# A change to a kernel

A Trainium2 kernel in raw Bass. Each change is traced through the code before it is run; then its result is given, and at the end why.

## The inputs

From the reference program:

~~~python
D_MODEL = 1024
BATCH = 1
SEQ = 1024
DEPTH = 1
D_MIX = D_MODEL
POOL_WIDTH = D_MIX // 4
POOL_WINDOWS = (2, 4, 8, 16)
N_POOL_GROUPS = len(POOL_WINDOWS)
POOL_GROUP_DIM = POOL_WIDTH // N_POOL_GROUPS
SSD_WIDTH = D_MIX - POOL_WIDTH
SSD_HEAD_DIM = 64
SSD_HEADS = SSD_WIDTH // SSD_HEAD_DIM
SSD_GROUPS = 4
SSD_HEADS_PER_GROUP = SSD_HEADS // SSD_GROUPS
SSD_STATE = 128
SSD_CONV = 4
SSD_CHUNK = 128
SSD_CONV_DIM = SSD_WIDTH + 2 * SSD_GROUPS * SSD_STATE
IN_PROJ_DIM = POOL_WIDTH + SSD_WIDTH + SSD_CONV_DIM + SSD_HEADS
N_EXPERT_GROUPS = 4
EXPERTS_PER_GROUP = 8
N_EXPERTS = N_EXPERT_GROUPS * EXPERTS_PER_GROUP
TOP_K = 2
EXPERT_FF = 512
MOE_BLOCK = 128
NORM_EPS = 1e-6
N_MIXERS = 4
HEAD_DIM = 64
N_Q_HEADS = D_MODEL // HEAD_DIM
N_KV_HEADS = 4
GQA_GROUP = N_Q_HEADS // N_KV_HEADS
ATTN_Q_DIM = N_Q_HEADS * HEAD_DIM
ATTN_KV_DIM = N_KV_HEADS * HEAD_DIM
ATTN_IN_DIM = ATTN_Q_DIM + 2 * ATTN_KV_DIM
SWA_WINDOW = 128
SWA_BLOCK = 128
MOBA_BLOCK = 256
def setup_inputs(seed=0):
    out = dict(first_inputs(seed))
    for name, value in second_inputs(seed + 1).items():
        if name != "x":
            out[name + "_2"] = value
    return out
def setup_inputs(seed=0):
    import zlib
    import numpy as np
    out = dict(_drawn_inputs(seed))
    spreads = {}
    factors = {'b_group': 6.06,
     'b_router': 4.984,
     'norm_mix_2': 5.799,
     'norm_ffn_2': 4.076,
     'swa_sinks_2': 31.464}
    for name, (base, spread) in spreads.items():
        noise = np.random.default_rng([zlib.crc32(name.encode()), seed]).standard_normal(out[name].shape)
        drawn = base * np.exp(spread * noise) if base else spread * noise
        out[name] = __import__('jax').numpy.asarray(drawn.astype(out[name].dtype))
    for name, factor in factors.items():
        out[name] = (out[name] * factor).astype(out[name].dtype)
    return out
~~~

## The kernel

This version passes the check below. Parts that the changes do not touch are left out, as marked.

~~~python
from contextlib import ExitStack, contextmanager
import concourse.bass as bass
from concourse import mybir
import numpy as np
ALU = mybir.AluOpType
ACT = mybir.ActivationFunctionType
AX = mybir.AxisListType
F32 = mybir.dt.float32
F32R = mybir.dt.float32r
I32 = mybir.dt.int32
P = 128
T = 1024
D = 1024
KT = D // P
NT = T // P
HALF = 512
# ... lines 17 to 19 left out
HEADS, HD, GROUPS, STATE = 12, 64, 4, 128
HPG = HEADS // GROUPS
CH = 128
NCH = T // CH
EG, EPG = 4, 8
NE = EG * EPG
FF = 512
TOK = 32
CT = P // TOK
EARLY = 3
NGRP = -(-(2 * T // TOK + NE - 1) // CT)
NTAB = NGRP * CT + CT
UT = KT + FF // P
NPAIR, RING, CODE = UT // 2, 17, 32
RING_AT = 6
IN_MIXER = 10
AHEAD = 6
FW, YW = FF // CT, D // CT
Q_HEADS, KV_HEADS = 16, 4
FFT = 2816 // P
# ... lines 40 to 68 left out
        self.sem = stage.sem("n_" + key)
# ... lines 70 to 110 left out
    def sb(self, name, shape, dt=F32):
        return self.ctx.enter_context(self.nc.sbuf_tensor(f"{self.name}_{name}", shape, dt))
    def ps(self, name, shape, dt=F32):
        return self.ctx.enter_context(self.nc.psum_tensor(f"{self.name}_{name}", shape, dt))
    def sem(self, name):
        self.sems.append(self.ctx.enter_context(self.nc.semaphore(f"{self.name}_{name}")))
        return self.sems[-1]
    def block(self):
        return self.nc.Block()
    def wait(self, eng, lane, name, i=None):
        count, per, trips = self.counts.get((self.name, lane.key, name), (CREDIT + 1, 0, 0))
        if trips and i is None:
            i = trips - 1
        eng.wait_ge(lane.sem, count + per * i if trips and per else count)
# ... lines 125 to 127 left out
        self.sem = {n: st.sem("s_" + n) for names in owner.values() for n in names}
# ... lines 129 to 135 left out
    def wait(self, e, name, step):
        e.wait_ge(self.sem[name], step + (self.lead + 1))
class Gemm:
    def __init__(self, st, kt=KT, psum=True, given=None, name="w"):
        self.st = st
# ... lines 141 to 157 left out
        raw, hi, lo = (x[:, b, 0:kt * P] for x in (self.raw, self.hi, self.lo))
# ... lines 159 to 179 left out
    def mult(self, pe, i, base, b, xh, xl, kt=KT, hs=(0, HALF), before=None, to=None):
# ... lines 181 to 198 left out
    def __init__(self, st, name, per=1):
        self.sem, self.per = st.sem("p_" + name), per
# ... lines 201 to 204 left out
    def wait(self, e, q, n=1):
        i, c = q
        at = self.per * (c + 2) + n
        e.wait_ge(self.sem, at if i is None else 2 * self.per * i + at)
# ... lines 209 to 215 left out
class Kernel:
# ... lines 217 to 227 left out
    def build(self, upto=None):
        nc = self.nc
        with ExitStack() as ctx:
            sb = lambda n, s, d=F32: ctx.enter_context(nc.sbuf_tensor(n, s, d))
# ... lines 232 to 237 left out
            x_at = nc.sbuf_base - 4 * KT * T
            self.s_xout = ctx.enter_context(nc.semaphore("x_out"))
            self.xt_dram = nc.dram_tensor("xt_scratch", (P, KT, T), F32).ap()
            self.acs_dram = nc.dram_tensor("acs_scratch", (NCH, HEADS, CH), F32).ap()
            self.h_dram = nc.dram_tensor("h_scratch", (T, D), F32).ap()
# ... lines 243 to 245 left out
            self.y_dram = nc.dram_tensor("y_scratch", (NGRP * P, D), F32).ap()
            with nc.sbuf_tensor("xh_mix", [P, KT, T], F32R) as self.xh, nc.sbuf_tensor("xl_mix", [P, KT, T], F32R) as self.xl:
                self.mixer_in()
                self.ssd()
                self.s_spill = ctx.enter_context(nc.semaphore("x_spilled"))
                self.weights = self.stage("moew")
# ... lines 252 to 257 stand in the diff
                self.weights.sb("room", [P, FF // P // 2 + RING, 2 * D])
                self.wup = self.places[:, 0:KT // 2, :].rearrange("p a (b d) -> p (a b) d", b=2)
                self.wdown = self.places[:, KT // 2:NPAIR, :].rearrange("p a (b d) -> p (a b) d", b=2)
                self.xg, self.idx = self.weights.sb("xg", [P, D]), self.weights.sb("idx", [P, 1], I32)
                self.s_idx, self.s_g = self.weights.sem("idx"), self.weights.sem("gathered")
                self.gate2 = self.weights.sb("gate2", [P, YW])
# ... lines 264 to 273 left out
    def const(self, name, rows=P):
        at = CONSTS[name]
        if at.start >= NEARLY:
            return self.late[0:rows, at.start - NEARLY:at.stop - NEARLY]
        return self.consts[0:rows, at]
    def rstd(self, st, sq_sum, total, rstd, name="rstd", after=None):
        def pe(e):
            after(e)
            for h in range(0, T, HALF):
                m = e.matmul(total[:, h:h + HALF], self.const("ones"), sq_sum[:, h:h + HALF], start=True, stop=True)
            st.pe(m, name + "_sum")
# ... lines 285 to 289 left out
        def act(e):
            st.wait(e, st.dve, name + "_inv")
            st.act(e.activation(rstd[:, :], rstd[:, :], ACT.Sqrt), name)
# ... lines 293 to 314 left out
        def act(e):
            if shift is not None:
                st.wait(e, st.dve, "mod")
            for k in range(KT):
                st.wait(e, st.dve, f"scaled{k}")
                if shift is None:
                    st.act(e.activation(self.xh[:, k, :], tmp[:, k % 4, :], ACT.Copy), f"hi{k}")
                else:
                    st.act(e.activation(self.xh[:, k, :], tmp[:, k % 4, :], ACT.Identity, bias=shift[:, k:k + 1]), f"hi{k}")
        def pool(e):
            for k in range(1, KT, 2) if shift is None else ():
                lo(e, k)
        return dve, act, pool
    def sum_squares(self, st, sq, acc, ready, each=lambda e, k: None):
        def act(e):
            ready(e)
            for k in range(KT):
                if k >= 2:
                    st.wait(e, st.dve, f"sq_added{k - 2}")
                each(e, k)
                st.act(e.activation(sq[:, k % 2, :], self.x[:, k, :], ACT.Square), f"sq{k}")
# ... lines 336 to 344 left out
    def modulation(self, st, wa, silu_c, s_wa, first, trips, per=3):
# ... lines 346 to 350 left out
        def dve(e, i):
            for k in range(per):
                e.wait_ge(s_wa[k], 16 * i + 16)
                e.scalar_tensor_tensor(wa[k], wa[k], 1.0, silu_c[:, :], ALU.mult, ALU.mult,
                                       accum_out=self.mod[:, bass.ds(per * i + (first + k), 1)]).then_inc(s_ada, 1)
# ... lines 356 to 364 left out
    def mixer_in(self):
# ... lines 366 to 368 left out
        PAD, NB, WA = 16, 4, 5
# ... lines 370 to 373 left out
        order = [t for k in range(KT) for t in (KT + k, k)] + [2 * KT, 2 * KT + 1, 46, 47]
        with self.stage("in") as st:
            g = Gemm(st)
            raw = st.sb("raw", [P, 2, PAD + T])
# ... lines 378 to 405 left out
            with st.block() as blk:
                @blk.sync
                def _(e):
                    def tokens(t):
                        e.dma_start(xtok[:, t, :], ins["x"][t]).then_inc(s_x[t], 16)
                    def ada(n):
                        if n >= WA:
                            e.wait_ge(s_first_ada, n - WA + 1)
                        e.dma_start(first_wa[:, n % WA, :], ins["w_ada"][order[n]]).then_inc(s_first_wa[n % WA], 16)
# ... lines 415 to 462 left out
                def _(e):
# ... lines 464 to 507 left out
                    ident = self.consts[0:HEADS, 0:HEADS]
# ... lines 509 to 638 left out
                def _(e):
# ... lines 640 to 644 left out
                    ones = slice(KT, 2 * KT)
# ... lines 646 to 649 left out
                    def ada(n):
                        e.wait_ge(s_first_wa[n % WA], 16 * (n // WA) + 16)
                        e.scalar_tensor_tensor(first_wa[:, n % WA, :], first_wa[:, n % WA, :], 1.0, silu_c, ALU.mult, ALU.mult,
                                               accum_out=self.mod[:, order[n]:order[n] + 1]).then_inc(s_first_ada, 1)
                    def inverse(q):
                        c = slice(NB * q, NB * q + NB)
                        st.wait(e, st.act, f"sq{NB * q + NB - 1}")
# ... lines 657 to 661 left out
                        st.dve(e.tensor_tensor(diag[q].rearrange("p (t n) -> p t n", n=P), self.const("ident").unsqueeze(1).to_broadcast([P, NB, P]),
                                               root[:, NB * q:NB * q + NB].unsqueeze(2).to_broadcast([P, NB, P]), ALU.mult), f"diag{q}")
# ... lines 664 to 716 left out
                    e.wait_ge(s_first_ada, len(order))
# ... lines 718 to 760 left out
                    for j in range(POOL_T):
# ... lines 762 to 774 left out
                        for half, src in ((0, s), (1, r)):
                            rows = slice(64 * half, 64 * half + 64)
# ... lines 777 to 788 left out
    def ssd(self):
# ... lines 790 to 793 left out
        with self.stage("ssd") as st:
# ... lines 795 to 807 left out
            s_row = [st.sem(f"row{b}") for b in range(3)]
# ... lines 809 to 823 left out
            with st.block() as blk:
                @blk.sync
                def _(e):
                    for c in range(NCH):
                        row = self.acs_dram[c].rearrange("h t -> (h t)").unsqueeze(0).to_broadcast([P, HEADS * CH])
                        if c >= 3:
                            wait(e, "y", c - 3)
                        e.dma_start(ce[c % 3], row).then_inc(s_row[c % 3], 16)
# ... lines 832 to 835 left out
                        if c == 3:
                            e.wait_ge(s_zeros, 1)
                            with e.Fori(2 * T // P, NGRP) as i:
                                e.dma_start(self.y_dram[bass.ds(i * P, P), :].rearrange("p (a d) -> p a d", a=2), zeros.unsqueeze(1).to_broadcast([P, 2, HALF])).then_inc(s_fill, 16)
# ... lines 840 to 844 left out
                def _(e):
                    steps.start(e, "pool")
                    d_skip = self.cols[:, COLS["d_skip"]]
                    e.tensor_tensor(skip[:, :, :], self.const("ident").unsqueeze(1).to_broadcast([P, SSD_T, P]),
                                    d_skip.unsqueeze(2).to_broadcast([P, SSD_T, P]), ALU.mult).then_inc(s_skip, 1)
# ... lines 850 to 908 left out
                def _(e):
                    steps.start(e, "act")
                    e.preload_act_table(ACT.Exp)
                    def exps(c):
                        b, row = c % 2, ce[c % 3]
# ... lines 914 to 991 left out
    def mixer_out(self):
# ... lines 993 to 995 left out
        with self.stage("mixout") as st:
# ... lines 997 to 1010 left out
            with st.block() as blk:
# ... lines 1012 to 1039 left out
                        st.pool(e.tensor_scalar(wide[:, k, :], self.const("ones"), shift[:, k:k + 1], None, ALU.mult), "wide")
# ... lines 1041 to 1045 left out
                def _(e):
# ... lines 1047 to 1055 left out
                    def spread(j):
                        if j:
                            st.wait(e, st.dve, f"normed1{j - 1}")
                        for q in range(2):
                            for h in range(2):
                                rows = slice(64 * h + 32 * q, 64 * h + 32 * q + 32)
# ... lines 1062 to 1160 left out
    def tables(self, sb):
        self.slots = sb("slots", [P, 2 * NT], I32)
        self.gates = sb("gates", [P, 2 * NT])
        self.expert_of = sb("expert_of", [P, NTAB], I32)
        self.copied_at, self.order = sb("copied_at", [P, NE], I32), sb("order", [P, NE], I32)
        self.groups = sb("groups", [P, 1], I32)
        self.rows = sb("rows", [P, NGRP + 2], I32)
        self.w_route, self.b_route = sb("w_route", [P, KT, EG + NE]), sb("b_route", [P, EG + NE])
        self.lg = self.w_route[:, :, :].rearrange("p k r -> p (k r)")
    def route(self):
# ... lines 1171 to 1187 stand in the diff
                if name not in W and n >= P and taken["at"] + n <= FF // P * D:
                    W[name] = spare[:, taken["at"]:taken["at"] + n]
                    taken["at"] += n
                elif name not in W:
                    W[name] = st.sb(name, [P, n])
                a = W[name][:, 0:n]
                if len(shape) == 2:
                    return a.rearrange("p (a b) -> p a b", b=shape[1])
# ... lines 1196 to 1205 stand in the diff
                def _(e):
                    e.dma_start(self.late[:, :], ins["consts"][:, NEARLY:NCONST]).then_inc(s_late, 16)
# ... lines 1208 to 1215 stand in the diff
                            st.wait(e, st.dve, "order")
                            o_reg = e.value_load(self.order[0:1, EARLY:EARLY + 1], min_val=0, max_val=NE - 1)
                        e.wait_ge(self.s_w[p], 16 * o)
                        e.dma_start(self.raw[:, at, :], self.expert_pair(o if o < EARLY else o_reg, p)).then_inc(self.s_w[p], 16)
                    e.wait_ge(self.s_spill, 16 * KT)
# ... lines 1221 to 1228 stand in the diff
                    for t in range(NT):
                        m = e.matmul(small[:, t:t + 1], self.acc_sq[:, t * P:(t + 1) * P], self.const("ones")[:, 0:1], start=True, stop=True)
                    st.pe(m, "sums")
                    def turn(t):
                        if t >= 2:
                            st.wait(e, st.act, f"htok{t - 2}")
                        for k in range(KT):
                            m = e.transpose(turned[t % 2][:, k * P:(k + 1) * P], x[:, k, t * P:(t + 1) * P], self.const("ident"))
                        st.pe(m, f"turned{t}")
                    for t in range(6):
                        turn(t)
                    st.wait(e, st.pool, "diag")
                    for j in range(CT):
# ... lines 1242 to 1251 stand in the diff
                    e.matmul(queue[:, 0:NE], units_p, at_p, start=True, stop=True)
# ... lines 1253 to 1268 stand in the diff
                    e.preload_act_table(ACT.Sqrt)
                    st.wait(e, st.dve, "inv")
                    st.act(e.activation(root[:, :], root[:, :], ACT.Sqrt), "root")
# ... lines 1272 to 1282 stand in the diff
                    st.act(e.activation(e_exp, e_exp, ACT.Exp), "e_exp")
                    e.wait_ge(self.s_spill, 16 * KT)
                    for p in range(NPAIR):
                        if p == KT // 2:
                            st.wait(e, st.pe, "rows")
# ... lines 1288 to 1290 left out
                def _(e):
                    dve = st.dve
                    dve.start(e)
                    def do(ins, name=None):
                        dve(ins, name)
                        dve.settle()
                    def over(a, *shape):
                        return a.to_broadcast([P, *shape])
                    iota8 = self.const("iota8")
                    def first_largest(v, n, onehot, most):
                        eq, low = buf(f"eq{n}", NT, n), buf("low", NT)
                        do(e.tensor_reduce(most, v, AX.X, ALU.max))
                        do(e.tensor_tensor(eq, v, over(most.unsqueeze(2), NT, n), ALU.is_equal))
                        do(e.scalar_tensor_tensor(eq, eq, -64.0, over(iota8[:, 0:n].unsqueeze(1), NT, n), ALU.mult, ALU.add))
                        do(e.tensor_reduce(low, eq, AX.X, ALU.min))
                        do(e.tensor_tensor(onehot, eq, over(low.unsqueeze(2), NT, n), ALU.is_equal))
                    PADS = NE // 2
                    run = [buf(f"run{b}", PADS + NE) for b in range(2)]
                    for b in range(2):
                        do(e.memset(run[b][:, 0:PADS], 0.0))
                    e.wait_ge(s_late, 16)
                    st.wait(e, st.pe, "sums")
                    do(e.tensor_scalar(root[:, :], small[:, 0:NT], 1.0 / D, EPS, ALU.mult, ALU.add))
                    do(e.reciprocal(root[:, :], root[:, :]), "inv")
                    st.wait(e, st.act, "root")
                    do(e.tensor_tensor(lg, lg, over(root[:, :].unsqueeze(2), NT, R), ALU.mult))
                    do(e.tensor_tensor(lg, lg, over(self.b_route[:, :].unsqueeze(1), NT, R), ALU.add))
                    g_one, g_most = buf("g_one", NT, EG), buf("g_most", NT)
                    first_largest(lg[:, :, 0:EG], EG, g_one, g_most)
                    do(e.tensor_tensor(g_exp, lg[:, :, 0:EG], over(g_most.unsqueeze(2), NT, EG), ALU.subtract), "g_arg")
                    el = lg[:, :, EG:].rearrange("p t (g x) -> p t g x", g=EG)
                    prod, within = buf("prod", NT, EG, EPG), buf("within", NT, EPG)
                    g_wide = over(g_one.unsqueeze(3), NT, EG, EPG)
                    do(e.tensor_tensor(prod, el, g_wide, ALU.mult))
                    do(e.tensor_reduce(within, prod.rearrange("p t g x -> p t x g"), AX.X, ALU.add))
                    one, most = [buf(f"one{k}", NT, EPG) for k in range(2)], [buf(f"most{k}", NT) for k in range(2)]
# ... lines 1327 to 1329 left out
                    do(e.tensor_tensor(e_exp, most[1], most[0], ALU.subtract), "e_arg")
                    hot = [buf(f"hot{k}", NT, EG, EPG) for k in range(2)]
                    for k in range(2):
# ... lines 1333 to 1347 stand in the diff
                    do(e.scalar_tensor_tensor(key, cnt, float(NE), self.const("prio"), ALU.mult, ALU.add))
                    do(e.tensor_tensor(cut, key[0:NE, :], ident_p, ALU.mult))
                    do(e.tensor_reduce(own, cut, AX.X, ALU.add))
                    do(e.tensor_scalar(cut, key[0:NE, :], own, None, ALU.is_gt))
                    do(e.tensor_reduce(more, cut, AX.X, ALU.add))
                    do(e.tensor_scalar(at_p, self.const("rank_at", rows=NE), more, None, ALU.is_equal))
                    do(e.tensor_scalar(nb, cnt, 1.0 / TOK, (TOK - 1) / (2.0 * TOK), ALU.mult, ALU.add))
                    do(e.tensor_scalar(nb, nb, ROUND, -ROUND, ALU.add, ALU.add))
                    do(e.tensor_tensor(cut, nb[0:NE, :], ident_p, ALU.mult))
                    do(e.tensor_reduce(units, cut, AX.X, ALU.add))
                    do(e.tensor_scalar(units_p, self.const("ones", rows=NE), units, None, ALU.mult), "at")
                    st.wait(e, st.pe, "queue")
                    do(e.tensor_copy(run[0][:, PADS:], queue[:, 0:NE]))
# ... lines 1361 to 1363 left out
                    end, start = run[1][:, PADS:], buf("start", NE)
                    do(e.tensor_tensor(start, end, queue[:, 0:NE], ALU.subtract))
# ... lines 1366 to 1377 stand in the diff
                    do(e.tensor_scalar(blocks, blocks, ROUND, -ROUND, ALU.add, ALU.add))
                    do(e.scalar_tensor_tensor(in_block, blocks, -float(P), slot, ALU.mult, ALU.add))
# ... lines 1380 to 1391 stand in the diff
                    do(e.tensor_scalar(first, first, 1.0, None, ALU.max))
                    do(e.tensor_copy(self.copied_at[:, :], first))
                    begun, ng = buf("begun", NGRP), buf("ng", 1)
                    do(e.tensor_tensor(begun, over(end[:, NE - 1:NE], NGRP), self.const("group_steps"), ALU.is_gt))
# ... lines 1396 to 1405 stand in the diff
                    do(e.tensor_scalar(turns, turns, ROUND, -ROUND, ALU.add, ALU.add))
                    do(e.tensor_scalar(ring, row, float(NPAIR), float(NPAIR + RING_AT), ALU.mult, ALU.add))
                    do(e.scalar_tensor_tensor(ring, turns, -float(RING), ring, ALU.mult, ALU.add))
                    do(e.tensor_tensor(ring, ring, changed, ALU.mult))
                    do(e.scalar_tensor_tensor(ring, row, float(CODE), ring, ALU.mult, ALU.add))
                    do(e.tensor_copy(self.expert_of[0:1, :], ring))
                    psum_, den = buf("g_sum", NT), buf("den", NT)
                    st.wait(e, st.act, "g_exp")
                    do(e.tensor_reduce(psum_, g_exp, AX.X, ALU.add))
# ... lines 1415 to 1419 left out
    def place(self, o, p):
        return (NPAIR * o + p + RING_AT) % RING
    def expert_pair(self, x, p):
        src, n = (self.ins["w13"], p) if p < KT // 2 else (self.ins["w2"], p - KT // 2)
        return src[x, n] if isinstance(x, int) else src[bass.ds(x, 1), n].rearrange("o p d -> (o p) d")
    def experts(self):
        raw, s_w = self.raw, self.s_w
# ... lines 1427 to 1429 left out
        with self.stage("moe") as st:
            wup, wdown = self.wup, self.wdown
            xg, idx, s_idx, s_g = self.xg, self.idx, self.s_idx, self.s_g
# ... lines 1433 to 1446 left out
            expert = lambda e, v: e.value_load(self.expert_of[0:1, bass.ds(v, 1)], min_val=0, max_val=CODE * NE - 1)
# ... lines 1448 to 1450 left out
            flat = lambda w, t, n: w[:, t:t + n, :].rearrange("p t d -> p (t d)")
            rows = lambda j: slice(TOK * j, TOK * (j + 1))
# ... lines 1453 to 1462 left out
            def copy_down(e, k, v, o):
                t, n = DOWN[k]
                e.wait_ge(s_w[t // 2], o // CODE * 16 + 16)
                e.wait_ge(s_downfree, FF // P * v + (t - KT + n))
# ... lines 1467 to 1498 left out
            with st.block() as blk:
                @blk.sync
                def _(e):
# ... lines 1502 to 1510 left out
                    source = e.value_load(self.order[0:1, EARLY:EARLY + 1], min_val=0, max_val=NE - 1)
                    load(EARLY, NPAIR - 1, 0, copied(1), source)
                    with e.Fori(1, NE - 3) as i:
                        gone = copied(i)
                        source = e.value_load(self.order[0:1, bass.ds(i + 3, 1)], min_val=0, max_val=NE - 1)
# ... lines 1516 to 1530 left out
                def _(e):
                    def gather(g):
                        e.nop(nofuse=True)
                        e.tensor_copy(idx[:, :], self.rows[:, g:g + 1] if isinstance(g, int) else self.rows[:, bass.ds(g, 1)]).then_inc(s_idx, 1)
                        e.wait_ge(s_idx, g + 1)
# ... lines 1536 to 1542 stand in the diff
                    gather(1)
                    e.wait_ge(s_g, 32)
                    e.wait_ge(s_xturn, 2)
                    gather(2)
                    with e.Fori(0, NGRP - 1) as i:
                        with e.If(i + 1 < n):
                            e.wait_ge(s_g, 16 * i + 48)
                            e.wait_ge(s_xturn, i + 3)
                            gather(i + 3)
                    e.wait_ge(s_g, 16 * n + 32)
                @blk.tensor
                def _(e):
                    n = ngroups(e)
                    e.sem_inc(s_upfree, KT)
                    e.sem_inc(s_downfree, FF // P)
                    def turn_x(g):
                        e.wait_ge(s_g, 16 * g + 16)
                        for k in range(KT):
                            m = e.transpose(xturn[:, k * P:(k + 1) * P], xg[:, k * P:(k + 1) * P], self.const("ident"))
# ... lines 1562 to 1642 left out
                def _(e):
# ... lines 1644 to 1649 left out
                    def turn_a(v):
                        e.wait_ge(s_act, v + 1)
                        e.wait_ge(s_downfree, FF // P * v + FF // P)
                        e.nop(nofuse=True)
                        e.transpose(at[:, :], act_[:, :]).then_inc(s_at, 1)
                    def y_out(v, u, g):
                        e.wait_ge(s_downfree, FF // P * v + 2 * (FF // P))
# ... lines 1657 to 1660 left out
                        b = g % 2 if isinstance(g, int) else bass.ds(g % 2, 1)
                        to = ysb[:, b, u, :] if isinstance(g, int) else ysb[:, b, u, :].rearrange("p o c -> p (o c)")
                        e.tensor_tensor(to, yp[u % 2][:, 0:YW], self.gate2[:, :], ALU.mult).then_inc(s_yout, 1)
                    def group(g, unit, first=False):
                        x = {} if first else {-1: expert(e, unit(-1))}
                        for u in range(CT):
# ... lines 1667 to 1671 left out
                            if u == 0:
                                x[1] = expert(e, unit(u + 1))
                            if u >= 2 or not first:
                                y_out(unit(u - 2), (u - 2) % CT, g if u >= 2 else g - 1)
                            def more():
                                if u == 0:
                                    x[0] = expert(e, unit(u))
                                if u < CT - 1:
                                    x[u + 2] = expert(e, unit(u + 2))
                            if u == 0 and not first:
                                copy_x_last(e, g)
# ... lines 1683 to 1691 stand in the diff
                            group(i + 1, lambda u: CT * i + (CT + u))
                    gated(CT * n + (CT - 1), CT - 1)
                    turn_a(CT * n + (CT - 1))
                    copy_down(e, "dve", CT * n + (CT - 1), final)
                    y_out(CT * n + (CT - 2), CT - 2, n)
                    y_out(CT * n + (CT - 1), CT - 1, n)
    def middle(self):
# ... lines 1699 to 1701 left out
        HT = NT // 2
# ... lines 1703 to 1707 left out
        with self.stage("mid") as st:
            g = Gemm(st, psum=False)
            g.acc = [st.ps(f"acc{b}", [P, HALF]) for b in range(2)]
            later = [st.sb(f"y{k}", [P, 2, D]) for k in range(2)]
            ys = lambda k, n: self.qkv[:, QKV - 2 * HT + 2 * n + k, :] if n < HT else later[k][:, n % 2, :]
            rows = [self.acc_sq[:, :].rearrange("p (r t) -> p r t", r=2), st.sb("rows1", [P, 2, HALF])]
            weigh = self.w_route[:, :, 0:TOK]
            squared = [sq[:, 0, :], sq[:, 1, :], rows[1][:, :, :].rearrange("p r t -> p (r t)"), self.acc_sq[:, :]]
            squared += [*squared[0:3], ys(0, NT - 1)]
            small, root, fold = st.sb("small", [P, 2, 2 * HT]), st.sb("root", [P, 2, 2 * HT]), st.sb("fold", [P, KT])
# ... lines 1718 to 1721 left out
            s_g = [st.sem(f"g{n}") for n in range(NT)]
# ... lines 1723 to 1726 left out
            with st.block() as blk:
# ... lines 1728 to 1739 left out
                def _(e):
                    def gather(n):
                        if n >= HT + 2:
                            st.wait(e, st.pe, f"turned{n - 2}")
                        for k in range(2):
                            at = n + NT * k
                            e.indirect_dma_start(out=ys(k, n), out_offset=None, in_=self.y_dram,
                                                 in_offset=bass.IndirectOffsetOnAxis(ap=self.slots[:, at:at + 1], axis=0)).then_inc(s_g[n], 16)
# ... lines 1748 to 1824 left out
                def _(e):
                    st.act.start(e)
                    e.preload_act_table(ACT.Sqrt)
                    def scale(n):
                        e.wait_ge(s_g[n], 32)
# ... lines 1830 to 1845 left out
                    def row(h, r):
# ... lines 1847 to 1871 left out
                def _(e):
# ... lines 1873 to 1893 left out
                    def squares(h):
# ... lines 1895 to 1899 left out
                        both = chunks(diag[:, 0, :])[:, :, 0::TOK // 2].rearrange("p c r -> p r c")
# ... lines 1901 to 1918 left out
                            st.dve(e.tensor_scalar(diag[:, t, :], self.const("ident"), root[:, h, at:at + 1], None, ALU.mult), f"diag{h}{r}")
                    def evict(h, j):
                        g.ready(e, j // 2, QKV * h, j % 2)
                        if j == 0:
                            st.wait(e, st.act, f"rows{h}1")
                        g.empty(e.tensor_tensor(self.qkv[:, j, half(h)], g.acc[j % 2][:, :], rows[h][:, 1, :], ALU.mult))
                    def renorm(h, k):
                        if k == 0:
                            st.wait(e, st.act, f"rows{h}0")
# ... lines 1928 to 1964 left out
    def attention(self):
# ... lines 1966 to 1968 left out
        with self.stage("att") as st:
# ... lines 1970 to 1973 left out
            small = lambda name: st.sb(name, [P, KV_HEADS, G4])
# ... lines 1975 to 1995 left out
            def both(u):
                return [(j, 4 * (u // 2) + j) for j in (2 * (u % 2), 2 * (u % 2) + 1)]
            with st.block() as blk:
# ... lines 1999 to 2077 left out
                def _(e):
# ... lines 2079 to 2089 left out
                    def even(u):
                        wait(e, "turned", both(u)[0][1])
# ... lines 2092 to 2112 left out
                def _(e):
# ... lines 2114 to 2125 left out
                    def shift(u):
                        wait(e, "scored", both(u)[1][1])
# ... lines 2128 to 2136 left out
                    def odd(u):
                        wait(e, "turned", both(u)[1][1])
# ... lines 2139 to 2178 left out
    def tail(self):
# ... lines 2180 to 2183 left out
        with self.ff as st:
# ... lines 2185 to 2220 left out
            prod, w_hi, w_lo, summed = (PerPair(st, n, k) for n, k in (("product", 7), ("w_hi", 7), ("w_lo", 7), ("summed", 4)))
# ... lines 2222 to 2232 left out
            with st.block() as blk:
                @blk.sync
                def _(e):
# ... lines 2236 to 2303 left out
                    def load_block(n, b):
                        prod.wait(e, Q((NPR, NPR + FF_DOWN)[n] - 1), b + 1)
# ... lines 2306 to 2340 left out
                    for k in range(FF_LAST):
                        prod.wait(e, LASTD, 2 if k < K2 else 4)
# ... lines 2343 to 2351 left out
                def _(e):
# ... lines 2353 to 2371 left out
                    prod.wait(e, LASTD, 2)
                    gd.split(e, 0, 0, 0, kt=FF_LAST)
                    prod.wait(e, LASTD, 4)
# ... lines 2375 to 2379 left out
                def _(e):
# ... lines 2381 to 2453 left out
                    for c in range(NPR, NPR + NDN):
                        q, d = Q(c), Q(c - NPR)
                        before = pair_at(d, -2)
                        for p in range(7):
# ... lines 2458 to 2461 left out
                            else:
                                drained.wait(e, *{0: (before, 7), 1: (before, 6), 2: (d, 1), 3: (before, 4), 4: (d, 3), 5: (d, 2), 6: (d, 5)}[p])
# ... lines 2464 to 2505 left out
                def _(e):
# ... lines 2507 to 2511 left out
                    def high(q, p, after=True):
                        if after:
                            prod.wait(e, pair_at(q, -1), p + 1)
# ... lines 2515 to 2519 left out
                    def keep(q, s, n):
                        prod.wait(e, q, n + 1)
# ... lines 2522 to 2559 left out
                    prod.wait(e, q0, 1)
# ... lines 2561 to 2565 left out
                    prod.wait(e, q0, 2)
                    keep_as(q0, 0, 1)
                    prod.wait(e, q0, 3)
# ... lines 2569 to 2577 left out
                    prod.wait(e, q1, 1)
# ... lines 2579 to 2582 left out
                    prod.wait(e, q1, 2)
# ... lines 2584 to 2588 left out
                    prod.wait(e, q1, 3)
                    step.wait(e, q0, 2)
                    keep_as(q1, 1, 2)
                    prod.wait(e, q1, 1)
# ... lines 2593 to 2680 left out
                def _(e):
# ... lines 2682 to 2752 left out
                    def corner(q, s):
                        prod.wait(e, q, 5)
# ... lines 2755 to 2759 left out
                    def gate_sum(q, s, h):
                        t = (t0, t1)[h][s]
                        prod.wait(e, q, 4 if h == 0 else 6)
# ... lines 2763 to 2769 left out
                    def times_up(q, s, h, n, made=lambda q: prod.wait(e, q, 7)):
# ... lines 2771 to 2788 left out
                    st.dve(e.tensor_tensor(diag, self.const("ident").unsqueeze(1).to_broadcast([P, NT, P]),
                                           rt[:, :].unsqueeze(2).to_broadcast([P, NT, P]), ALU.mult), "diag")
# ... lines 2791 to 2794 left out
                    for h in range(2):
                        by_root(q0, 0, h, lambda: silu.wait(e, q0, h + 1), step)
                        times_up(q0, 0, h, h + 3, lambda q: prod.wait(e, q1, 1))
# ... lines 2798 to 2839 left out
                    def drain(q, p):
                        d, (ja, jb) = down_pair(q), down_tiles(q)
                        j, h = ((ja, 0), (jb, 1), (ja, 1), (ja, 0), (jb, 1), (ja, 1), (jb, 0))[p]
                        prod.wait(e, q, p + 1)
# ... lines 2844 to 2913 left out
def layout(a):
# ... lines 2915 to 2966 left out
    rows = down.reshape(FFT, P, D)
# ... lines 2968 to 3003 left out
~~~

## The check

Each version is built for the chip and then run in the instruction-level simulator with its race detector on. The run must end, and the outputs must be finite and agree with the reference within bounds. A version can fail by a data race, a semaphore race, a deadlock, NaN or inf, wrong values, a read of memory that it has not written, or a refusal by the build. The simulator fills memory that was never written with NaN and refuses most reads of bytes that still belong to an earlier tile.

## Change 1, to the kernel above

~~~diff
--- before.py
+++ after.py
@@ -252,6 +252,7 @@
                 self.s_w = [self.weights.sem(f"w{p}") for p in range(UT // 2)]
                 self.s_copied = [self.weights.sem(f"copied{p}") for p in range(NPAIR)]
                 self.places = nc.alloc_sbuf_tensor_at("places", [P, NPAIR + RING, 2 * D], F32, offset=x_at)
+                self.hot_r = nc.alloc_sbuf_tensor_at("hot_r", [P, FF // P * D], F32R, offset=x_at + 4 * KT * D)
                 self.raw = self.places[:, NPAIR:, :]
                 self.mixer_out()
             with self.weights:
@@ -1171,17 +1172,20 @@
         ins, nc, x = self.ins, self.nc, self.x
         R, NB = EG + NE, NGRP + 2
         with self.stage("route") as st:
-            HTOK = RING_AT - NT // 2
-            htok = lambda t: self.raw[:, HTOK + t // 2, t % 2 * D:(t % 2 + 1) * D]
+            HBUF = 4
+            HTOK = RING_AT - HBUF // 2
+            htok = lambda t: self.raw[:, HTOK + t % HBUF // 2, t % 2 * D:(t % 2 + 1) * D]
             root = st.sb("root", [P, NT])
             self.late, s_late = st.sb("late", [P, NCONST - NEARLY]), st.sem("late")
             spare = self.wdown.rearrange("p t d -> p (t d)")
-            one_p = spare[:, 0:2 * NT * P].rearrange("p (n t) -> p n t", t=P)
             taken = {"at": 2 * NT * P}
             turned = [st.ps(f"turned{b}", [P, D]) for b in range(2)]
+            exact = st.sb("exact", [P, 2, P], F32R)
+            ones_r, before_r = exact[:, 0, :], exact[:, 1, :]
             ranks, small, queue, wide2 = (st.ps(n, [P, HALF]) for n in ("ranks", "small", "queue", "wide2"))
             diag = self.xg
-            s_h = st.sem("h")
+            s_h = [st.sem(f"h{b}") for b in range(HBUF)]
+            stored = 16 * (NT // HBUF)
             W = {}
             def buf(name, *shape):
                 n = int(np.prod(shape))
@@ -1196,10 +1200,14 @@
                 if len(shape) == 3:
                     return a.rearrange("p (a b c) -> p a b c", b=shape[1], c=shape[2])
                 return a
-            both, one_g = buf("both", NT * NE), buf("one_g", 2 * NT, NB)
+            one_p_r = self.hot_r[:, 0:2 * NT * P].rearrange("p (n t) -> p n t", t=P)
+            both = self.hot_r[:, taken["at"]:taken["at"] + NT * NE]
+            taken["at"] += NT * NE
+            one_g_r = self.hot_r[:, taken["at"]:taken["at"] + 2 * NT * NB].rearrange("p (n t) -> p n t", t=NB)
+            one_g = buf("one_g", 2 * NT, NB)
             g_exp, e_exp = buf("g_exp", NT, EG), buf("e_exp", NT)
             expert = buf("expert", 1)
-            units_p, at_p, start_p = buf("units_p", P)[0:NE, :], buf("at_p", NE)[0:NE, :], buf("start_p", NE)[0:NE, :]
+            units_p, at_p, start_p = buf("units_p", P)[0:NE, :], buf("at_p", NE)[0:NE, :], st.sb("start_p", [P, NE], F32R)[0:NE, :]
             lg = self.lg.rearrange("p (t r) -> p t r", r=R)
             with st.block() as blk:
                 @blk.sync
@@ -1208,8 +1216,9 @@
                     for n in range(IN_MIXER, RING + AHEAD):
                         o, p = n // NPAIR, n % NPAIR
                         at = self.place(o, p)
-                        if at == HTOK:
-                            e.wait_ge(s_h, 16 * NT)
+                        if HTOK <= at < RING_AT:
+                            for b in range(2):
+                                e.wait_ge(s_h[2 * (at - HTOK) + b], stored)
                         if n >= RING:
                             e.wait_ge(self.s_copied[n - RING], 2)
                         if (o, p) == (EARLY, 0):
@@ -1221,8 +1230,19 @@
                 @blk.gpsimd
                 def _(e):
                     st.pool.start(e)
+                    e.wait_ge(s_late, 16)
+                    st.pool(e.tensor_copy(ones_r, self.const("ones")))
+                    st.pool(e.tensor_copy(before_r, self.const("before")), "exact")
                     for k in range(KT):
                         st.pool(e.tensor_scalar(diag[:, k * P:(k + 1) * P], self.const("ident"), self.mod[:, 40 + k:41 + k], None, ALU.mult), "diag")
+                    for b in range(HBUF):
+                        e.wait_ge(s_h[b], stored)
+                    st.wait(e, st.pe, "gate2")
+                    st.wait(e, st.dve, "rows")
+                    e.tensor_copy(self.idx[:, :], self.rows[:, 0:1]).then_inc(self.s_idx, 1)
+                    e.wait_ge(self.s_idx, 1)
+                    e.indirect_dma_start(out=self.xg[:, :], out_offset=None, in_=self.h_dram,
+                                         in_offset=bass.IndirectOffsetOnAxis(ap=self.idx[:, 0:1], axis=0)).then_inc(self.s_g, 16)
                 @blk.tensor
                 def _(e):
                     st.pe.start(e)
@@ -1242,10 +1262,15 @@
                         m = e.matmul(wide2[TOK * j:TOK * (j + 1), 0:YW], self.const("ones")[:, 0:TOK], diag[:, YW * j:YW * (j + 1)],
                                      start=True, stop=True, tile_position=(0, TOK * j))
                     st.pe(m, "gate2")
+                    st.wait(e, st.pool, "exact")
                     st.wait(e, st.dve, "chosen")
-                    e.matmul(ranks[:, 0:NT * NE], self.const("before"), both, start=True, stop=True)
-                    m = e.matmul(ranks[:, NT * NE:2 * NT * NE], self.const("ones"), both, start=True, stop=True)
-                    st.pe(m, "ranked")
+                    m = e.matmul(small[:, NT * NE:2 * NT * NE], ones_r, both, start=True, stop=True)
+                    st.pe(m, "totals")
+                    e.matmul(ranks[:, 0:NT * NE], before_r, both, start=True, stop=False, skip_group_check=True)
+                    for t in range(NT - 1):
+                        one_tile = both[:, t * NE:(t + 1) * NE].unsqueeze(1).to_broadcast([P, NT - 1 - t, NE])
+                        m = e.matmul(ranks[:, (t + 1) * NE:NT * NE].rearrange("p (t x) -> p t x", x=NE), ones_r, one_tile,
+                                     start=False, stop=False, skip_group_check=True)
                     for t in range(6, NT):
                         turn(t)
                     st.wait(e, st.dve, "at")
@@ -1253,16 +1278,18 @@
                     m = e.matmul(queue[0:1, NE:2 * NE], self.const("tokid", rows=NE)[:, 0:1], at_p, start=True, stop=True)
                     st.pe(m, "queue")
                     st.wait(e, st.dve, "start")
-                    m = e.matmul(queue[:, 2 * NE:3 * NE], self.const("ones", rows=NE), start_p, start=True, stop=True)
+                    m = e.matmul(ranks[:, 0:NT * NE].rearrange("p (t x) -> p t x", x=NE), ones_r[0:NE, :],
+                                 start_p.unsqueeze(1).to_broadcast([NE, NT, NE]), start=False, stop=True, skip_group_check=True)
                     st.pe(m, "starts")
+                    st.wait(e, st.act, "gate2")
+                    st.wait(e, st.dve, "expert")
+                    m = e.matmul(wide2[0:1, YW:YW + P], expert, self.const("ident"), start=True, stop=True)
+                    st.pe(m, "expert_row")
                     for n in range(2 * NT):
                         if n % NT == 0:
                             st.wait(e, st.dve, f"one_p{n // NT}")
-                        m = e.matmul(small[:, NT:NT + NB], one_p[:, n, :], one_g[:, n, :], start=(n == 0), stop=(n == 2 * NT - 1))
+                        m = e.matmul(small[:, NT:NT + NB], one_p_r[:, n, :], one_g_r[:, n, :], start=(n == 0), stop=(n == 2 * NT - 1))
                     st.pe(m, "rows")
-                    st.wait(e, st.dve, "expert")
-                    m = e.matmul(small[0:1, P:2 * P], expert, self.const("ident"), start=True, stop=True)
-                    st.pe(m, "expert_row")
                 @blk.scalar
                 def _(e):
                     st.act.start(e)
@@ -1272,11 +1299,13 @@
                     st.act.settle()
                     for t in range(NT):
                         st.wait(e, st.pe, f"turned{t}")
+                        if t >= HBUF:
+                            e.wait_ge(s_h[t % HBUF], 16 * (t // HBUF))
                         st.act(e.activation(htok(t), turned[t % 2][:, :], ACT.Copy, scale=root[:, t:t + 1]), f"htok{t}")
                         st.act.settle()
-                        e.dma_start(self.h_dram[t * P:(t + 1) * P, :], htok(t)).then_inc(s_h, 16)
+                        e.dma_start(self.h_dram[t * P:(t + 1) * P, :], htok(t)).then_inc(s_h[t % HBUF], 16)
                     st.wait(e, st.pe, "gate2")
-                    st.act(e.activation(self.gate2[:, :], wide2[:, 0:YW], ACT.Copy))
+                    st.act(e.activation(self.gate2[:, :], wide2[:, 0:YW], ACT.Copy), "gate2")
                     st.wait(e, st.dve, "g_arg")
                     st.act(e.activation(g_exp, g_exp, ACT.Exp), "g_exp")
                     st.wait(e, st.dve, "e_arg")
@@ -1333,15 +1362,9 @@
                         do(e.tensor_tensor(hot[k], over(one[k].unsqueeze(2), NT, EG, EPG), g_wide, ALU.mult))
                     flat = [buf(f"hot{k}", NT * NE) for k in range(2)]
                     do(e.tensor_tensor(both, flat[0], flat[1], ALU.add), "chosen")
-                    st.wait(e, st.pe, "ranked")
-                    rank, tot = buf("rank", NT, NE), one_p[:, NT:NT + 2, :].rearrange("p a b -> p (a b)").rearrange("p (t x) -> p t x", x=NE)
-                    upto, cnt = buf("prod", NT, NE), buf("cnt", NE)
-                    do(e.tensor_copy(tot, ranks[:, NT * NE:2 * NT * NE].rearrange("p (t x) -> p t x", x=NE)))
-                    do(e.memset(upto[:, 0, :], 0.0))
-                    for t in range(1, NT):
-                        do(e.tensor_tensor(upto[:, t, :], upto[:, t - 1, :], tot[:, t - 1, :], ALU.add))
-                    do(e.tensor_tensor(cnt, upto[:, NT - 1, :], tot[:, NT - 1, :], ALU.add))
-                    do(e.tensor_tensor(rank, ranks[:, 0:NT * NE].rearrange("p (t x) -> p t x", x=NE), upto, ALU.add))
+                    st.wait(e, st.pe, "totals")
+                    cnt = buf("cnt", NE)
+                    do(e.tensor_reduce(cnt, small[:, NT * NE:2 * NT * NE].rearrange("p (t x) -> p x t", x=NE), AX.X, ALU.add))
                     nb, key, cut = buf("nb", NE), buf("key", NE), buf("cut", NE)[0:NE, :]
                     ident_p = self.const("ident", rows=NE)[:, 0:NE]
                     own, more, units, starts = (buf(n, 1)[0:NE, :] for n in ("own", "more", "units", "starts"))
@@ -1366,12 +1389,15 @@
                     do(e.tensor_tensor(cut, start[0:NE, :], at_p, ALU.mult))
                     do(e.tensor_reduce(starts, cut, AX.X, ALU.add))
                     do(e.tensor_scalar(start_p, ident_p, starts, float(TOK), ALU.mult, ALU.mult), "start")
+                    ended = buf("ended", NE)
+                    do(e.tensor_scalar(ended, end, self.const("tokid")[:, 0:1], None, ALU.is_le))
+                    do(e.tensor_reduce(expert, ended, AX.X, ALU.add))
+                    do(e.tensor_scalar(expert, expert, float(NE - 1), None, ALU.min), "expert")
+                    do(e.tensor_copy(self.order[0:1, :], queue[0:1, NE:2 * NE]), "order")
                     st.wait(e, st.pe, "starts")
-                    do(e.tensor_tensor(rank, rank, over(queue[:, 2 * NE:3 * NE].unsqueeze(1), NT, NE), ALU.add))
-                    do(e.tensor_copy(self.order[0:1, :], queue[0:1, NE:2 * NE]), "order")
                     slot = buf("slot", 2 * NT)
                     for k in range(2):
-                        do(e.tensor_tensor(flat[k], flat[k], buf("rank", NT * NE), ALU.mult))
+                        do(e.tensor_tensor(flat[k], flat[k], ranks[:, 0:NT * NE], ALU.mult))
                         do(e.tensor_reduce(slot[:, k * NT:(k + 1) * NT], buf(f"hot{k}", NT, NE), AX.X, ALU.add))
                     in_block, blocks = buf("in_block", 2 * NT), buf("blocks", 2 * NT)
                     do(e.tensor_scalar(blocks, slot, 1.0 / P, -(P - 1) / (2.0 * P), ALU.mult, ALU.add))
@@ -1380,12 +1406,8 @@
                     do(e.tensor_tensor(one_g, over(blocks.unsqueeze(2), 2 * NT, NB), over(self.const("iota128")[:, 0:NB].unsqueeze(1), 2 * NT, NB), ALU.is_equal))
                     for k in range(2):
                         c = slice(k * NT, (k + 1) * NT)
-                        do(e.tensor_tensor(one_g[:, c, :], one_g[:, c, :], over(self.const("tokid").unsqueeze(2), NT, NB), ALU.mult))
-                        do(e.tensor_tensor(one_p[:, c, :], over(in_block[:, c].unsqueeze(2), NT, P), over(self.const("iota128").unsqueeze(1), NT, P), ALU.is_equal), f"one_p{k}")
-                    ended = buf("ended", NE)
-                    do(e.tensor_scalar(ended, end, self.const("tokid")[:, 0:1], None, ALU.is_le))
-                    do(e.tensor_reduce(expert, ended, AX.X, ALU.add))
-                    do(e.tensor_scalar(expert, expert, float(NE - 1), None, ALU.min), "expert")
+                        do(e.tensor_tensor(one_g_r[:, c, :], one_g[:, c, :], over(self.const("tokid").unsqueeze(2), NT, NB), ALU.mult))
+                        do(e.tensor_tensor(one_p_r[:, c, :], over(in_block[:, c].unsqueeze(2), NT, P), over(self.const("iota128").unsqueeze(1), NT, P), ALU.is_equal), f"one_p{k}")
                     do(e.tensor_copy(self.slots[:, :], slot))
                     first = buf("first", NE)
                     do(e.scalar_tensor_tensor(first, start, 1.0, end, ALU.add, ALU.min))
@@ -1396,10 +1418,11 @@
                     do(e.tensor_reduce(ng, begun, AX.X, ALU.add))
                     do(e.tensor_scalar(ng, ng, -1.0, None, ALU.add))
                     do(e.tensor_copy(self.groups[:, :], ng))
+                    st.wait(e, st.pe, "rows")
+                    do(e.tensor_copy(self.rows[:, :], small[:, NT:NT + NB]), "rows")
                     st.wait(e, st.pe, "expert_row")
-                    do(e.tensor_copy(self.rows[:, :], small[:, NT:NT + NB]), "rows")
                     row, ring, turns, changed = (buf(n, NTAB)[0:1, :] for n in ("row", "ring", "turns", "changed"))
-                    do(e.tensor_copy(row, small[0:1, P:P + NTAB]))
+                    do(e.tensor_copy(row, wide2[0:1, YW:YW + NTAB]))
                     do(e.memset(changed[:, 0:1], 1.0))
                     do(e.tensor_tensor(changed[:, 1:], row[:, 1:], row[:, 0:NTAB - 1], ALU.is_gt))
                     do(e.tensor_scalar(turns, row, float(NPAIR) / RING, (RING_AT + 0.5) / RING - 0.5, ALU.mult, ALU.add))
@@ -1536,7 +1559,6 @@
                         e.nop(nofuse=True)
                         e.indirect_dma_start(out=xg[:, :], out_offset=None, in_=self.h_dram,
                                              in_offset=bass.IndirectOffsetOnAxis(ap=idx[:, 0:1], axis=0)).then_inc(s_g, 16)
-                    gather(0)
                     n = ngroups(e)
                     e.wait_ge(s_g, 16)
                     e.wait_ge(s_xturn, 1)
@@ -1683,9 +1705,9 @@
                             copy_up(e, "dve", unit(u + 1), UP_DVE, x[u + 1], more)
                             if u == CT - 1:
                                 copy_x(e, "dve", g + 1)
-                    final = expert(e, CT * n + (CT - 1))
                     copy_x(e, "dve", 0)
                     copy_x_last(e, 0)
+                    final = expert(e, CT * n + (CT - 1))
                     group(0, lambda u: u, True)
                     with e.Fori(0, NGRP - 1) as i:
                         with e.If(i < n):
~~~

### Trace

**Step 1, the hunks in order.**
- `hot_r`: F32R alias, 4096 words per partition, at `x_at + 4 * KT * D`.
- Route setup: `HBUF = 4`, `HTOK = 4`, new `exact` and four `s_h`; F32 `one_p` goes.
- Operands: `one_p_r`, `both`, `one_g_r` in `hot_r`; `start_p` becomes an F32R `st.sb`.
- Sync: waits on places 4 and 5.
- Pool: copies to `exact`; gather 0 moved here, touching `idx`, `xg`, `s_idx`, `s_g`.
- PE: totals to `small`, ranks accumulated in `ranks`, expert row to `wide2`.
- ACT: `htok` reuse wait; "gate2" named.
- DVE: prefix chain removed, expert and order earlier, reads of `ranks`, `wide2`.
- Experts: `gather(0)` dropped; `final` after `copy_x`.

**Step 2, where does `hot_r` lie?** `places` starts at `x_at`. `wup` is 4 places of 2048 words, 32768 bytes; `4 * KT * D` is 4·8·1024 = 32768. `wdown` is places 4 and 5, 4096 words, so `hot_r` covers exactly `wdown`, which is `spare`. `one_p_r` takes words 0 to 2047, below the initial `taken`. `both` takes 2048 to 2303, and `taken` advances. `one_g_r` starts at 2304 with 16·26 = 416 words, without advancing. Does the next `buf` then trample it? That `buf` is `one_g` itself: 416 is at least 128, so it gets 2304 to 2719, the same bytes. The only use of the overlap is `e.tensor_tensor(one_g_r[:, c, :], one_g[:, c, :], ...)`, element onto the same element, `tensor_tensor`, identical order. Later bufs start at 2720: `units_p`, `prod`, `hot0`, `hot1` end at 3616. All fit.

**Step 3, when is `wdown` overwritten?** ACT waits `st.wait(e, st.pe, "rows")` at `p == KT // 2`. PE "rows" follows every matmul over `both`, `one_p_r`, `one_g_r`, and DVE's uses of `hot0/1` precede "one_p1". The buffers seen after it (`first`, `begun`, `row`, 100 words) are below P and sit outside `spare`. Lines 1415 to 1419 are left out.

**Step 4, `htok` slots.** t = 0..7 gives places 4,4,5,5,4,4,5,5, halves alternating. At t=4, ACT waits `s_h[0] >= 16`, which only the DMA of t=0 can supply, because t=4's DMA is issued later by ACT itself. At t=7, `s_h[3] >= 16`. Each semaphore ends at 32 = `stored`. Sync: n=13, 14 load places 2, 3, no longer used by `htok`; n=15 (place 4) waits `s_h[0]`, `s_h[1]`; n=16 (place 5) waits `s_h[2]`, `s_h[3]`. The pairing matches.

**Step 5, accumulation in `ranks`.** The first matmul has `start=True` over columns 0..255. For t=0 the output is columns 32..255 with a moving operand [P,7,32]; t=3 covers 128..255 with 4 copies; t=6 covers 224..255 with one. Then `start_p` adds over all 256 with `stop=True`. Does another `start=True` hit this bank in between? Transposes go to `turned`, queue to `queue`; PSUM is 4 banks for `turned` plus four single ones, eight. The Trainium skill's PSUM page says a `first_mm` clears only its own bank and quadrants, so the bits here stay set and the later matmuls add. Value: exclusive count inside the tile, plus earlier tiles, plus 32·start, the old sum.

**Step 6, `small` and `wide2`.** Totals go to columns 256..511. `start=True` clears bits, not data; the sums in columns 0..7 were read before "inv", long before "chosen". `cnt` is reduced after "totals"; PE next writes `small` after "one_p0", which DVE issues after that read settles. Rows use 8..33. `wide2[0:1, 256:384]` is written after ACT "gate2", so ACT's read of that bank is over; DVE waits "expert_row" and takes 100 columns of 128. `ranks` is read after "starts", with no further PE write there. `queue` is not written after "queue". No same-bank pair is left unordered.

**Step 7, is F32R exact enough, and legal?** Masks, `ones` and `before` are 0/1. `start_p` is at most about 95·32, seven significant bits. Token numbers reach 1023, ten bits. The Trainium skill does not say how many bits F32R keeps; the hi/lo scheme implies reduced precision, but these are small integers. Every F32R operand is written through an F32R name: `both`, `one_p_r`, `one_g_r`, `start_p` by DVE, `exact` by Pool, whose copies wait `s_late`; PE waits "exact". `units_p` and `at_p` stay F32 as a pair. Moving widths of 256, 224..32 and 26 stay inside a bank.

**Step 8, cycles.** PE: sums, turns 0..5, gate2, "exact", "chosen". DVE needs only "sums" and ACT "root" up to "chosen". PE turn 6 needs `htok4`, which needs one DMA. PE then waits "at" (DVE waits "totals", already issued), "start", then ACT "gate2", which follows `htok7` and turn 7, already issued. "expert" now stands before DVE's `st.wait(e, st.pe, "starts")`; without that move PE would still get it, since starts precedes the wait. DVE waits "rows", then "expert_row", which PE completes earlier. "order" frees Sync. No ring closes.

**Step 9, early gather.** Pool waits all four `s_h` at 32 (all of `h_dram` stored), "gate2" (PE finished reading `diag`, which is `xg`), and "rows". Then `idx` is copied, `s_idx` reaches 1, waited, as the skill's GPSIMD page requires between cores. `s_g` reaches 16. In experts, `e.wait_ge(s_g, 16)` precedes `gather(1)`, whose copy makes `s_idx` 2 and waits `g + 1` = 2. So `idx` is not rewritten under the gather. The semaphores are of the `weights` stage, which outlives route.

**Step 10, remaining places.** `final` is only a register load placed later; its use stays after the loop. Removed names `tot`, `upto`, `rank` have no printed reader. `exact` adds 1 KiB to the route stage; the total cannot be formed from the printed lines.

**Step 11, weighing.** No fault was found. The riskiest new access is gather 0 into `xg` while route is still running, closed by `st.wait(e, st.pe, "gate2")` with the `s_h` and "rows" waits. Residual doubt lies in SBUF room and in builder rules for F32R. The forecast is a pass.

Verdict before the run: it passes the check (chance of passing: 82 in 100).

### Result

The version passed the check. It also gave the right result on a Trainium2 chip.

## Why change 1 passed

A near version failed with a data race:

~~~text
PsumBankConflict: PSUM bank conflict (core 0): DVE READ(route_ranks) and the earlier PE WRITE(route_ranks) both use PSUM bank 4, partitions 0-31, and nothing orders them: the earlier instruction is PE instruction #2164 and engine DVE is only synchronized with PE instructions through #2156.
Prior Instruction I-3754 :  PE Matmult out=[dt.float32@route_ranks_set+224:[[512, 128], [1, 32]]] in=[dt.float32r@hot_r_2706_set+2240:[[4096, 128], [1, 32]], dt.float32r@route_exact_set:[[256, 128], [1, 128]]] start_tensor_calc=False stop_tensor_calc=False tile_size=(128, 128) tile_position=(0, 0) 
[cut]
~~~

From that version to this one (the hunks that bear on the fault; 3 others are left out):

~~~diff
--- before.py
+++ after.py
@@ -1265,5 +1265,5 @@
                     st.wait(e, st.pool, "exact")
                     st.wait(e, st.dve, "chosen")
-                    m = e.matmul(ranks[:, NT * NE:2 * NT * NE], ones_r, both, start=True, stop=True)
+                    m = e.matmul(small[:, NT * NE:2 * NT * NE], ones_r, both, start=True, stop=True)
                     st.pe(m, "totals")
                     e.matmul(ranks[:, 0:NT * NE], before_r, both, start=True, stop=False, skip_group_check=True)
@@ -1364,5 +1365,5 @@
                     st.wait(e, st.pe, "totals")
                     cnt = buf("cnt", NE)
-                    do(e.tensor_reduce(cnt, ranks[:, NT * NE:2 * NT * NE].rearrange("p (t x) -> p x t", x=NE), AX.X, ALU.add))
+                    do(e.tensor_reduce(cnt, small[:, NT * NE:2 * NT * NE].rearrange("p (t x) -> p x t", x=NE), AX.X, ALU.add))
                     nb, key, cut = buf("nb", NE), buf("key", NE), buf("cut", NE)[0:NE, :]
                     ident_p = self.const("ident", rows=NE)[:, 0:NE]
~~~

The place that could most easily have broken is the count of tokens per expert. DVE reads it while PE is still accumulating ranks.

PE signals "totals", then without a wait issues the `before_r` matmul and seven more, t = 0 to 6, all into `ranks`. DVE waits only for "totals" before its reduce. The passing version keeps the two apart by bank: `small[:, NT * NE:2 * NT * NE]` is both the matmul's output and the reduce's input. PE next writes `small` in the rows matmuls, after "one_p0", which DVE signals later than that reduce.

The near version put the totals in the upper half of `ranks`. Its message names a DVE read of `route_ranks`, likely that reduce, and a PE write at `route_ranks_set+224` of 32 columns: the t = 6 matmul, whose operand offset 2240 is 2048 + 6·32. Eight instructions separate #2156 from #2164. That matches one `before_r` matmul plus seven if #2156 is the totals matmul.

The columns are disjoint, but the rule, stated by the Trainium skill's PSUM page and applied by the message, goes by bank and quadrant, not by address. The page says such a collision raises an error on the chip; the near version's chip behaviour is not run.

The trace in hindsight. The forecast was right. Step 6 decided it: totals in `small`, the next PE write there held behind "one_p0", and `ranks` read after "starts". Step 5's layout agrees with the message, which puts `route_ranks` in bank 4 after four banks of `turned`.

Step 8 is false in "DVE needs only "sums" and ACT "root" up to "chosen"": DVE also has `e.wait_ge(s_late, 16)`, met by Sync's load of `self.late`, so no cycle follows. That step also passes over left-out lines 1327 to 1329. Step 3 rests partly on left-out lines 1415 to 1419, and step 9's "outlives route" on the left-out body of `with self.weights:`.

The result settles the open doubts about SBUF room and the build's F32R rules, and the chip run gave right values.

To carry over. When a change lets PE keep accumulating into a PSUM tensor after signalling an earlier result, without a wait for the other engine's read of that result, check that the read lies in a different bank (or quadrant), not merely in different columns.
